# A change to a kernel

A Trainium2 kernel in raw Bass. Each change is traced through the code before it is run; then its result is given, and at the end why.

## The inputs

From the reference program:

~~~python
D_MODEL = 1024
BATCH = 1
SEQ = 512
DEPTH = 1
HEAD_DIM = 64
FOX_HEADS = 8
SWA_Q_HEADS = 8
SWA_KV_HEADS = 2
SWA_GROUP = SWA_Q_HEADS // SWA_KV_HEADS
WINDOW = 128
Q_BLOCK = 128
ROPE_THETA = 10000.0
D_FF = -(-8 * D_MODEL // (3 * 256)) * 256
DEEPNORM_ALPHA = (2 * DEPTH) ** 0.25
DEEPNORM_BETA = (8 * DEPTH) ** -0.25
LN_EPS = 1e-5
FOX_W = FOX_HEADS * HEAD_DIM
SWA_QW = SWA_Q_HEADS * HEAD_DIM
SWA_KVW = SWA_KV_HEADS * HEAD_DIM
IN_COLS = 3 * FOX_W + FOX_HEADS + SWA_QW + 2 * SWA_KVW + 2 * D_MODEL
kernel_name = "fox_swa_sink_gated_hybrid_deepnorm"
_drawn_inputs = setup_inputs
def setup_inputs(seed: int = 0) -> dict:
    key = jax.random.key(seed)
    ks = jax.random.split(key, 16)
    L = DEPTH
    nrm = jax.random.normal
    x = nrm(ks[0], (BATCH, SEQ, D_MODEL), jnp.float32)
    col_scale = jnp.concatenate([
        jnp.ones((2 * FOX_W,), jnp.float32),
        jnp.full((FOX_W,), DEEPNORM_BETA, jnp.float32),
        jnp.ones((FOX_HEADS + SWA_QW + SWA_KVW,), jnp.float32),
        jnp.full((SWA_KVW,), DEEPNORM_BETA, jnp.float32),
        jnp.ones((2 * D_MODEL,), jnp.float32)])
    w_in = nrm(ks[1], (L, D_MODEL, IN_COLS), jnp.float32) * (D_MODEL ** -0.5) * col_scale
    b_forget = 1.0 + 0.1 * nrm(ks[2], (L, FOX_HEADS), jnp.float32)
    attn_sinks = 0.5 * nrm(ks[3], (L, SWA_Q_HEADS), jnp.float32)
    w_o_fox = nrm(ks[4], (L, FOX_W, D_MODEL), jnp.float32) * (FOX_W ** -0.5)
    w_o_swa = nrm(ks[5], (L, SWA_QW, D_MODEL), jnp.float32) * (SWA_QW ** -0.5)
    w_out = nrm(ks[6], (L, D_MODEL, D_MODEL), jnp.float32) * (D_MODEL ** -0.5) * DEEPNORM_BETA
    ln1_g = 1.0 + 0.02 * nrm(ks[7], (L, D_MODEL), jnp.float32)
    ln1_b = 0.02 * nrm(ks[8], (L, D_MODEL), jnp.float32)
    w_gate = nrm(ks[9], (L, D_MODEL, D_FF), jnp.float32) * (D_MODEL ** -0.5)
    w_up = nrm(ks[10], (L, D_MODEL, D_FF), jnp.float32) * (D_MODEL ** -0.5)
    w_down = nrm(ks[11], (L, D_FF, D_MODEL), jnp.float32) * (D_FF ** -0.5) * DEEPNORM_BETA
    ln2_g = 1.0 + 0.02 * nrm(ks[12], (L, D_MODEL), jnp.float32)
    ln2_b = 0.02 * nrm(ks[13], (L, D_MODEL), jnp.float32)
    return {"x": x, "w_in": w_in, "b_forget": b_forget, "attn_sinks": attn_sinks,
            "w_o_fox": w_o_fox, "w_o_swa": w_o_swa, "w_out": w_out,
            "ln1_g": ln1_g, "ln1_b": ln1_b, "w_gate": w_gate, "w_up": w_up,
            "w_down": w_down, "ln2_g": ln2_g, "ln2_b": ln2_b}
def setup_inputs(seed=0):
    import zlib
    import numpy as np
    out = dict(_drawn_inputs(seed))
    spreads = {}
    factors = {'b_forget': 64.0,
     'attn_sinks': 31.676,
     'ln1_g': 2.756,
     'ln1_b': 2.87,
     'ln2_g': 8.362,
     'ln2_b': 7.942}
    for name, (base, spread) in spreads.items():
        noise = np.random.default_rng([zlib.crc32(name.encode()), seed]).standard_normal(out[name].shape)
        drawn = base * np.exp(spread * noise) if base else spread * noise
        out[name] = __import__('jax').numpy.asarray(drawn.astype(out[name].dtype))
    for name, factor in factors.items():
        out[name] = (out[name] * factor).astype(out[name].dtype)
    return out
~~~

## The kernel

This version passes the check below. Parts that the changes do not touch are left out, as marked.

~~~python
from contextlib import ExitStack
import numpy as np
import concourse.bass as bass
from concourse import mybir
ALU = mybir.AluOpType
ACT = mybir.ActivationFunctionType
F32 = mybir.dt.float32
F32R = mybir.dt.float32r
BF16 = mybir.dt.bfloat16
AX_X = mybir.AxisListType.X
P = 128
SEQ = 512
D = 1024
D_FF = 2816
HD = 64
HEADS = 8
FOX_W = HEADS * HD
KV_W = 2 * HD
# ... lines 19 to 22 left out
TB = SEQ // P
KC = D // P
FT = D_FF // P
N_QS = (0, 1, 4, 5)
N_VK = (2, 3)
N_QF = 6
N_KF = 10
N_V = 14
N_G = 18
# ... lines 32 to 46 stand in the diff
PAIRS = FT // 2
PARTS = 6
A11, A21, A12, A22, D5, S6 = range(PARTS)
S7, S3 = A21, D5
W11, W12, W22, W21 = range(4)
T1, T3, T2, T4 = range(4)
BX, BY, BZ = 4, 6, 2
PRODUCTS = ((D5, True, T1, BZ, True), (A11, False, W11, BX, True), (S3, False, W22, BZ, False),
            (S6, True, T2, BX, False), (A12, False, W21, BY, True), (S7, True, T3, BX, False),
            (A22, True, T4, BX, False))
M5, M1, M3, M6, M2, M7, M4 = range(len(PRODUCTS))
ITEMS = len(PRODUCTS) * PAIRS
RING = 8
DN_RAW = 4
# ... lines 61 to 67 left out
VK_BANKS = slice(1, 5)
K_BANK = 7
C_BANK = 0
V_BANKS = (2, 3, 4, 7)
# ... lines 72 to 77 stand in the diff
    return [a for a in range(UNITS) if unit_step(a) + stage == n]
def proj_bank(n):
    if n in N_QS:
# ... lines 81 to 96 left out
def half(g):
    return slice(g * HD, (g + 1) * HD)
def bias_rows(g):
    return slice((1 - g) * HD, (1 - g) * HD + 32)
# ... lines 101 to 111 stand in the diff
        def at(name, kb, shape, dt=F32):
            return nc.alloc_sbuf_tensor_at(name, shape, dt, offset=base + int(kb * 1024))
        def sem(name):
            return ctx.enter_context(nc.semaphore(name))
        xh = at("xh", 0, [P, KC, SEQ], F32R)
# ... lines 117 to 128 stand in the diff
        kl_s = at("kl_s", 52, [P, SEQ], F32R)
        v_s = at("v_s", 54, [P, TB, 2, 2 * HD], F32R)
        rope1 = [at("rope1_even", 58, [P, SEQ]), at("rope1_odd", 134, [P, SEQ])]
        rope2 = at("rope2", 60, [P, SEQ])
        rope3 = at("rope3", 62, [P, SEQ])
        gates = at("gates", 32, [P, KC, 2, SEQ])
        hTh = at("hTh", 32, [P, KC, SEQ], F32R)
        hTl = at("hTl", 48, [P, KC, SEQ], F32R)
# ... lines 137 to 146 left out
        parts = at("parts", 80, [P, PAIRS, PARTS * 2 * P])
# ... lines 148 to 154 left out
        mt1 = at("mt1", 136, [P, SEQ])
        mt2 = at("mt2", 138, [P, SEQ])
        mg = at("mg", 140, [P, 2, SEQ])
# ... lines 158 to 164 stand in the diff
        bias_l32 = at("bias_l32", 191.5, [32, SEQ])
        tri = at("tri", 195.5, [P, P])
        ones = at("ones", 196, [P, P])
        stack = at("stack", 196.5, [P, TB, 64])
# ... lines 169 to 188 left out
        tw = nc.dram_tensor("tw", (PAIRS, 4, P, 512), F32, kind="Internal").ap()
        ps = ctx.enter_context(nc.psum_tensor("ps", [P, 8, 512], F32))
# ... lines 191 to 195 left out
        slab_landed = [sem(f"slab_landed{r}") for r in range(RAW)]
        cs_landed = sem("cs_landed")
        cs_tok_landed = sem("cs_tok_landed")
        late_landed = [sem(f"late_landed{k}") for k in range(len(LATE))]
# ... lines 200 to 207 left out
        hi_ready = sem("hi_ready")
        lo_ready = sem("lo_ready")
        slab_done = sem("slab_done")
# ... lines 211 to 268 left out
        ln_left = sem("ln_left")
        ln_right = sem("ln_right")
        hT_done = sem("hT_done")
# ... lines 272 to 281 stand in the diff
        item_hi = sem("item_hi")
        item_ready = sem("item_ready")
        item_done = sem("item_done")
# ... lines 285 to 287 left out
        def slot(ring, n, width=D):
            start = slot_start(n)
            return ring[:, start:start + width]
        def slot_start(n):
            return 2 * D + KC // 2 * VK_W if n == N_VK[1] else n % SPL * D
        def raw_of(n):
            if n < FIRST:
                return first_raw[:, n, 0:width_of(n)]
            return raw[:, (n % RAW) * D:(n % RAW + 1) * D]
        def ready(n):
            return n + 1 if n < N_FF else n + 1 - len(LATE)
        def landed_count(n):
            late = sum(m % RAW == n % RAW for m in LATE if m < n)
            return 16 * ((n - FIRST) // RAW + 1 - late)
        def width_of(n):
            return KC // 2 * VK_W if n in N_VK else D
        def item_part(e):
            p, i = divmod(e, PAIRS)
            return parts[:, i, PRODUCTS[p][0] * 2 * P:(PRODUCTS[p][0] + 1) * 2 * P]
        def item_raw(e):
            return raw[:, e % DN_RAW * 512:(e % DN_RAW + 1) * 512]
        def item_slot(ring, e):
            return ring[:, item_offset(e):item_offset(e) + 512]
        block = ctx.enter_context(nc.Block())
        @block.sync
        def _(sp):
            def load(n):
                if n < FIRST:
                    src = vk_slabs[n - N_VK[0]]
                    sp.dma_start(first_raw[:, n, 0:width_of(n)], src).then_inc(first_landed[n], 16)
                else:
                    sp.dma_start(raw[:, (n % RAW) * D:(n % RAW + 1) * D], slabs[n - 2])\
                        .then_inc(slab_landed[n % RAW], 16)
            for c in range(KC):
                sp.dma_start(x_raw[:, c, :], xT[c]).then_inc(x_landed[c], 16)
# ... lines 323 to 327 left out
            sp.dma_start(cs[:, :, :], rope).then_inc(cs_landed, 16)
            for n in range(2, FIRST + RAW):
                load(n)
                if n == 2:
                    sp.dma_start(cs_tok[:, :, :, :], rope_tok).then_inc(cs_tok_landed, 16)
            def load_ring(first, end):
                with sp.Fori(0, (end - first) // RAW) as i:
                    for r in range(RAW):
                        n = first + r
                        sp.wait_ge(lo_ready, i * RAW + ready(n) - RAW)
                        sp.dma_start(raw[:, (n % RAW) * D:(n % RAW + 1) * D],
                                     slabs[bass.ds(i * RAW + (n - 2), 1)].rearrange("a p n -> (a p) n"))\
                            .then_inc(slab_landed[n % RAW], 16)
            load_ring(FIRST + RAW, N_FF - len(LATE))
            for k in range(len(LATE)):
                n = N_FF - len(LATE) + k
                sp.wait_ge(lo_ready, ready(n) - RAW)
                load(n)
# ... lines 346 to 360 stand in the diff
                for q in range(2):
                    sp.wait_ge((ln_left, ln_right)[q], TB + t + 1)
                    cols = slice(512 * q, 512 * q + 512)
                    sp.dma_start(out[t * P:(t + 1) * P, cols], res[:, t, cols]).then_inc(out_landed, 16)
            sp.wait_ge(out_landed, 16 * 2 * TB)
        @block.gpsimd
        def _(pool):
# ... lines 368 to 370 left out
            pool.memset(stack[:, :, :], 1.0).then_inc(consts_made, 1)
# ... lines 372 to 384 left out
            pool.dma_start(sel_sb[:, :], sel).then_inc(small_landed, 16)
            pool.dma_start(bf_sb[:, :], b_forget.partition_broadcast(P)).then_inc(small_landed, 16)
            pool.dma_start(sink_sb[:, :], sinks.partition_broadcast(P)).then_inc(small_landed, 16)
            for k in range(len(N_QS)):
                pool.wait_ge(rope_rot, k + 1)
                if k == 0:
                    pool.wait_ge(cs_landed, 16)
# ... lines 392 to 397 stand in the diff
            pool.dma_start(ln1p[:, 1, :], ln1_b.partition_broadcast(P)).then_inc(res_landed, 16)
            def right_half(k):
                r = res[:, k % TB, D // 2:D]
                b = (ln1p, ln2p)[k // TB][:, 1, D // 2:D]
# ... lines 402 to 442 stand in the diff
                pool.tensor_tensor(part(i, S3), part(i, S6), part(i, A12), ALU.add).then_inc(s3_made, 1)
            pool.wait_ge(ln2_landed, 32)
            pool.wait_ge(ln_right, RIGHT_BY_POOL[-1])
            right_half(RIGHT_BY_POOL[-1])
        @block.scalar
        def _(act):
            def slab_hi(n):
                if n < FIRST:
                    act.wait_ge(first_landed[n], 16)
                else:
                    act.wait_ge(slab_landed[n % RAW], landed_count(n))
                    act.wait_ge(slab_done, n - SPL + 1)
                act.activation(slot(sh, n, width_of(n)), raw_of(n), ACT.Copy).then_inc(hi_ready, 1)
            def late_slab_hi(k):
                act.wait_ge(late_landed[k], 16)
                act.activation(late_sh[:, k, :], late_raw[:, k, :], ACT.Copy).then_inc(late_hi, 1)
            def rope_rotate(n, k):
                b = proj_bank(n)
                act.wait_ge(slab_done, n + 1)
# ... lines 462 to 562 left out
            def h_hi(t):
                act.wait_ge(hT_done, t + 1)
                for q in range(2):
                    src = ps[:, WOUT_BANKS[t][q], :].rearrange("p (c k) -> p c k", c=4)
# ... lines 567 to 584 left out
            for n in range(1, N_WOUT + KC - WOUT_TAIL + 1):
# ... lines 586 to 617 left out
                    if n == m + 1 + (k >= 2):
                        rope_split(m, k)
                if N_WO < n <= N_WOUT:
# ... lines 621 to 678 stand in the diff
                    if e == M7 * PAIRS + RING + 5 * (k - TB):
                        rstd_root(k)
# ... lines 681 to 684 left out
        def _(dve):
            def slab_lo(n):
                dve.wait_ge(hi_ready, ready(n))
                w = width_of(n)
                dve.tensor_tensor(slot(sl, n, w), raw_of(n), slot(sh, n, w).bitcast(F32),
                                  ALU.subtract).then_inc(lo_ready, 1)
            def late_slab_lo(k):
                dve.wait_ge(late_hi, k + 1)
                low(late_sl[:, k, :], late_raw[:, k, :], late_sh[:, k, :]).then_inc(late_lo, 1)
            def low(dst, src, hi):
                return dve.tensor_tensor(dst, src, hi.bitcast(F32), ALU.subtract)
            def rope_cosine(n, k):
                dve.wait_ge(slab_done, n + 1)
# ... lines 698 to 701 left out
                dve.scalar_tensor_tensor(out=rope1[k % 2][:, :], in0=ps[:, proj_bank(n), :],
                                         scalar=SCALE, in1=cs[:, 0, :],
                                         op0=ALU.mult, op1=ALU.mult).then_inc(rope_cos, 1)
            def rope_add(k):
                dve.wait_ge(rope_sin, k + 1)
                dve.wait_ge(rope_cos, k + 1)
                dve.tensor_tensor(rope1[k % 2][:, :], rope1[k % 2][:, :], rope3[:, :], ALU.add).then_inc(rope_sum, 1)
# ... lines 709 to 855 left out
            def take_o(a):
                j, g = unit_place(a)
                dst = o_s if a < 8 else o_f
# ... lines 859 to 917 left out
            def root_end(k):
                _, _, r, y = (rstd[:, k % 2, q:q + 1] for q in range(4))
# ... lines 920 to 947 left out
            def to_variance(t):
                first, second = residual(t, 0), residual(t, 1)
                statistics(t, 0, first)
                variance(t, statistics(t, 1, second))
            def h_lo(t):
                tok = slice(t * P, (t + 1) * P)
                for q in range(2):
                    dve.wait_ge(hT_hi, 2 * t + q + 1)
                    src = ps[:, WOUT_BANKS[t][q], :].rearrange("p (c q) -> p c q", c=4)
# ... lines 957 to 1028 left out
            scale_both(2)
            to_variance(3)
            centre_both(3)
# ... lines 1032 to 1060 stand in the diff
                if before:
                    dve.wait_ge(bank_taken, before)
                else:
# ... lines 1064 to 1071 left out
            def take_bank(p, b):
# ... lines 1073 to 1084 left out
                else:
                    into_residual(2 + b, 0, BX + b, ALU.add, 0)
            def take_product(p):
                dve.wait_ge(item_done, PAIRS * (p + 1))
                for b in range(2):
                    take_bank(p, b)
# ... lines 1091 to 1101 stand in the diff
                    take_product(e // PAIRS - 1)
                if e == M4 * PAIRS + 3:
                    dve.wait_ge(block0_done, 1)
                    take_bank(M7, 0)
                    dve.wait_ge(item_done, PAIRS * (M7 + 1))
# ... lines 1107 to 1130 left out
            dve.wait_ge(item_done, ITEMS)
# ... lines 1132 to 1136 left out
        def _(pe):
# ... lines 1138 to 1201 left out
            def values(a):
                _, g = unit_place(a)
# ... lines 1204 to 1206 left out
                for kb, (col, w) in enumerate(key_regions(a)):
                    v = v_s[:, kb, g, :] if a < 8 else v_f[:, kb, a - 8, :]
                    for part in (pth, ptl):
                        last = pe.matmul(ps[:, O_BANK, kb * P:kb * P + w], v, part[:, col:col + w],
                                         start=(kb == 0 and part is pth), stop=(kb == TB - 1 and part is ptl),
                                         skip_group_check=True)
                last.then_inc(pv_done, 1)
            def cumulative():
                pe.wait_ge(fg_dve, 14)
                pe.wait_ge(qk_taken, 8)
                pe.matmul(ps[:, C_BANK, 0:TB * HEADS], tri[:, :], fg[:, 9, :], start=True, stop=False,
                          skip_group_check=True)
# ... lines 1219 to 1250 left out
            def slab(n, between):
# ... lines 1252 to 1255 left out
                if n in N_VK:
                    for t in range(TB):
                        dst = ps[:, VK_BANKS.start + t, 0:VK_W]
# ... lines 1259 to 1286 left out
            def first_slabs():
                for c in range(KC):
                    for n in range(2):
                        dst = ps[:, proj_bank(n), :]
# ... lines 1291 to 1332 left out
            def by_blocks(n0, first, count, lhs, banks, slab_wait, hook, signal_slabs):
                end = first + count - 1
                for t in range(TB):
# ... lines 1336 to 1339 left out
                    for c, q in order:
# ... lines 1341 to 1345 left out
                        if signal_slabs and t == TB - 1:
                            if q == 1:
                                last.then_inc(slab_done, 1)
                        elif c == end:
                            last.then_inc(block_done, 1)
            for c in range(KC - WOUT_TAIL):
                n = N_WOUT + c
                pe.wait_ge(lo_ready, n + 1)
# ... lines 1354 to 1361 left out
                last.then_inc(slab_done, 1)
            def turn_h(t):
# ... lines 1364 to 1368 left out
                last.then_inc(hT_done, 1)
            def wait_wout(c):
                pe.wait_ge(lo_ready, N_WOUT + c + 1)
# ... lines 1372 to 1377 left out
            by_blocks(N_WOUT, KC - WOUT_TAIL, WOUT_TAIL, merged, WOUT_BANKS, wait_wout, between_wout, True)
            def ff_slab(n, f, w, tokens, signal):
                for c in range(KC):
                    last = mm3(ps[:, FF_BANKS[f % 2][w], tokens], *cut(n, c * P, (c + 1) * P),
                               hTh[:, c, tokens], hTl[:, c, tokens], start=(c == 0), stop=(c == KC - 1))
                if signal:
                    last.then_inc(slab_done, 1)
# ... lines 1385 to 1390 stand in the diff
                elif r == 2:
                    turn_h(3)
# ... lines 1393 to 1405 stand in the diff
                dst = ps[:, bank + b, :]
                tok = slice(b * P, (b + 1) * P)
                lh, ll = ah[:, e % RING, tok], al[:, e % RING, tok]
                rh, rl = item_slot(sh, e), item_slot(sl, e)
                start, stop = first and i == 0, i == PAIRS - 1
# ... lines 1411 to 1417 stand in the diff
                    elif p == M2:
                        pe.wait_ge(ff_done, FT)
                    elif p == M7:
# ... lines 1421 to 1426 left out
                if b == 1:
                    last.then_inc(item_done, 1)
# ... lines 1429 to 1456 left out
def lay_out_slabs(w_in, w_o_fox, w_o_swa, w_out, w_gate, w_up, w_down):
    cols = np.cumsum([FOX_W, FOX_W, FOX_W, HEADS, FOX_W, KV_W, KV_W, D, D])
    qf, kf, vf, fl, qs, ks, vs, gf, gs = np.split(w_in, cols[:-1], axis=1)
    def by_columns(w):
        n = w.shape[1] // P
        return w.reshape(KC, P, n, P).transpose(2, 1, 0, 3).reshape(n, P, D)
    qs = qs.reshape(D, 2, 4, HD).transpose(0, 2, 1, 3).reshape(D, FOX_W)
    os_ = w_o_swa.reshape(2, 4, HD, D).transpose(1, 0, 2, 3).reshape(FOX_W, D)
    qs = by_columns(qs)
    v = vf.reshape(4, 2, P, FOX_W).transpose(0, 2, 1, 3).reshape(4, P, D)
    gates = np.stack([by_columns(gf), by_columns(gs)], axis=1).reshape(16, P, D)
# ... lines 1468 to 1489 stand in the diff
        "sel": head_selector(),
        "b_forget": np.ascontiguousarray(a["b_forget"][0]),
        "sinks": np.ascontiguousarray(a["attn_sinks"][0]),
        "ln1_g": np.ascontiguousarray(a["ln1_g"][0]),
# ... lines 1494 to 1504 left out
~~~

## The check

Each version is built for the chip and then run in the instruction-level simulator with its race detector on. The run must end, and the outputs must be finite and agree with the reference within bounds. A version can fail by a data race, a semaphore race, a deadlock, NaN or inf, wrong values, a read of memory that it has not written, or a refusal by the build. The simulator fills memory that was never written with NaN and refuses most reads of bytes that still belong to an earlier tile.

## Change 1, to the kernel above

~~~diff
--- before.py
+++ after.py
@@ -32,15 +32,15 @@
 N_WO = 34
 N_WOUT = 42
 N_FF = 50
-N_DN = N_FF + 2 * FT
-SLABS = N_DN
+FF_PLAIN = 2
+N_SEVEN = FT - FF_PLAIN
 VK_W = 2 * KV_W + HEADS
 FIRST = 4
 HALF_AFTER = (0, 3)
 RAW = 2
 SPL = 4
 AHEAD = SPL - 1
-LATE = tuple(range(N_FF, N_FF + 4))
+LATE = tuple(range(N_FF, N_FF + 2 * FF_PLAIN))
 LATE_STEP = N_WOUT + 1
 PART = (slice(0, D // 2), slice(D // 2, D))
 WOUT_TAIL = 4
@@ -72,6 +72,16 @@
 O_BANK = 1
 WOUT_BANKS = ((6, 7), (0, 1), (2, 3), (4, 5))
 FF_BANKS = ((6, 7), (0, 1))
+P1, P5, P6, P2, P7, P3, P4 = range(1, 8)
+SEVEN = 7
+X_BANK = (2, 4)
+YZ_BANK = (3, 5)
+HALF = SEQ // 2
+V5, V6, V7 = range(3)
+RAW_A11, RAW_S1, RAW_S3, RAW_A12, RAW_A22, RAW_BLOCKS = range(6)
+W_SLOT = {P1: 0, P5: 1, P6: 2, P7: 3, P2: 4, P3: 5, P4: 6}
+SPLITS = ((RAW_A11, 0, 2, P5), (RAW_S1, 2, 1, P6), (RAW_S3, 3, 2, P7), (RAW_A12, 5, 2, P4))
+ITEM_SLOT = (7, 0, 1, 2, 4, 3, 5, 6)
 def unit_step(a):
     return 6 + a if a < 8 else 19 + a - 8
 def units_at(n, stage):
@@ -101,11 +111,11 @@
 def zero_rows(g):
     return slice((1 - g) * HD + 32, (1 - g) * HD + HD)
 def item_offset(e):
-    return (N_DN + e // 2) % SPL * D + e % 2 * 512
+    return ITEM_SLOT[e % RING] * 512
 def unit_place(a):
     u = a % 8
     return u // 2, u % 2
-def program(nc, xT, x, slabs, vk_slabs, wdn, rope, rope_tok, sel, b_forget, sinks, ln1_g, ln1_b, ln2_g, ln2_b, out):
+def program(nc, xT, x, slabs, vk_slabs, gu, wdn, rope, rope_tok, sel, b_forget, sinks, ln1_g, ln1_b, ln2_g, ln2_b, out):
     ctx = ExitStack()
     with ctx:
         base = -(-nc.sbuf_base // 64) * 64
@@ -117,12 +127,13 @@
         xl = at("xl", 16, [P, KC, SEQ], F32R)
         mh = at("mh", 0, [P, KC, SEQ], F32R)
         ml = at("ml", 16, [P, KC, SEQ], F32R)
-        stage = at("stage", 0, [P, 4, 512])
-        tsum = at("tsum", 8, [P, 4, 512])
+        vt = at("vt", 0, [P, 3, 2, KC // 2, HALF], F32R)
         ah = at("ah", 0, [P, RING, 2 * P], F32R)
         al = at("al", 8, [P, RING, 2 * P], F32R)
-        sg = at("sg", 16, [P, 2, SEQ])
-        ln2p = at("ln2p", 20, [P, 2, D])
+        sg = at("sg", 24, [P, 2, SEQ])
+        zt = at("zt", 28, [P, 2, HALF])
+        up2 = at("up2", 30, [P, 2, HALF])
+        ln2p = at("ln2p", 32, [P, 2, D])
         x_raw = at("x_raw", 32, [P, KC, SEQ])
         q_s = at("q_s", 32, [P, HEADS, SEQ], F32R)
         kh_s = at("kh_s", 48, [P, 2, SEQ], F32R)
@@ -158,7 +169,9 @@
         late_sh = at("late_sh", 88, [P, len(LATE), D], F32R)
         late_sl = at("late_sl", 104, [P, len(LATE), D], F32R)
         late_raw = at("late_raw", 120, [P, len(LATE), D])
+        hT_f = at("hT_f", 120, [P, KC, SEQ])
         raw = at("raw", 151, [P, RAW * D])
+        raw_f = [at("raw_f_even", 149, [P, RAW_BLOCKS, 512]), at("raw_f_odd", 191.5, [P, RAW_BLOCKS, 512])]
         sh = at("sh", 159, [P, SPL * D + 64], F32R)
         sl = at("sl", 175.25, [P, SPL * D + 64], F32R)
         cs = at("cs", 191.5, [P, 2, SEQ])
@@ -272,10 +285,26 @@
         hT_hi = sem("hT_hi")
         hT_ready = sem("hT_ready")
         silu_done = sem("silu_done")
+        hT_kept = sem("hT_kept")
+        v_sum = sem("v_sum")
+        v_hi_made = sem("v_hi_made")
+        v_lo_made = sem("v_lo_made")
+        column_landed = [sem(f"column_landed{r}") for r in range(2)]
+        s13_made = [sem(f"s13_made{r}") for r in range(2)]
+        s2_made = sem("s2_made")
+        s4_made = sem("s4_made")
+        split_hi = sem("split_hi")
+        split_lo = sem("split_lo")
+        product_done = sem("product_done")
+        x_kept = sem("x_kept")
+        z_kept = sem("z_kept")
+        up2_made = sem("up2_made")
+        gate_made = sem("gate_made")
         ff_done = sem("ff_done")
-        stage_landed = sem("stage_landed")
-        t_summed = sem("t_summed")
-        t_stored = sem("t_stored")
+        t_copied = sem("t_copied")
+        t_first = sem("t_first")
+        t_second = sem("t_second")
+        t_made = sem("t_made")
         part_made = sem("part_made")
         s3_made = sem("s3_made")
         item_landed = [sem(f"item_landed{r}") for r in range(DN_RAW)]
@@ -346,15 +375,21 @@
                 if k == 0:
                     sp.wait_ge(slab_done, N_WOUT)
                 sp.dma_start(late_raw[:, k, :], slabs[LATE[k] - 2]).then_inc(late_landed[k], 16)
-            load_ring(LATE[-1] + 1, SLABS)
+            for k in range(N_SEVEN):
+                if k == 0:
+                    sp.wait_ge(lo_ready, N_FF)
+                elif k == 1:
+                    sp.wait_ge(hT_done, TB)
+                else:
+                    sp.wait_ge(split_lo, 4 * (k - 1))
+                sp.dma_start(raw_f[k % 2][:, :, :], gu[k][:, 0:RAW_BLOCKS, :]).then_inc(column_landed[k % 2], 16)
             for e in range(ITEMS):
                 p, i = divmod(e, PAIRS)
                 _, summed, w, _, _ = PRODUCTS[p]
                 if e == 0:
-                    sp.wait_ge(t_stored, 16 * PAIRS)
-                if e < DN_RAW:
-                    sp.wait_ge(lo_ready, ready(N_DN - 2) + e // 2)
-                else:
+                    sp.wait_ge(t_made, 16 * PAIRS)
+                    sp.wait_ge(split_lo, 4 * (N_SEVEN - 1))
+                if e >= DN_RAW:
                     sp.wait_ge(item_ready, e - DN_RAW + 1)
                 sp.dma_start(item_raw(e), (tw if summed else wdn)[i, w]).then_inc(item_landed[e % DN_RAW], 16)
             for t in range(TB):
@@ -392,6 +427,23 @@
                 else:
                     pool.wait_ge(rope_sum, k)
                 pool.tensor_tensor(rope3[:, :], rope2[:, :], cs[:, 1, :], ALU.mult).then_inc(rope_sin, 1)
+            def flat(a):
+                return a.rearrange("q (a b) n -> q a (b n)", b=2)
+            def t_sums(i):
+                pool.dma_start(flat(tw[i]), flat(wdn[i])).then_inc(t_copied, 16)
+                pool.wait_ge(t_copied, 16 * (i + 1))
+                pool.dma_start(flat(tw[i, T1:T3 + 1]), flat(wdn[i, W12:W22 + 1]), accum_op=ALU.add,
+                               max_dma_last_dim=4096).then_inc(t_first, 16)
+                pool.wait_ge(t_first, 16 * (i + 1))
+                pool.dma_start(flat(tw[i, T2:T2 + 1]), flat(tw[i, T1:T1 + 1]), accum_op=ALU.add,
+                               max_dma_last_dim=4096).then_inc(t_second, 16)
+                pool.wait_ge(t_second, 16 * (i + 1))
+                pool.dma_start(flat(tw[i, T4:T4 + 1]), flat(tw[i, T2:T2 + 1]), accum_op=ALU.add,
+                               max_dma_last_dim=4096).then_inc(t_made, 16)
+            T_FIRST = 7
+            pool.wait_ge(slab_done, N_QF)
+            for i in range(T_FIRST):
+                t_sums(i)
             pool.wait_ge(pv_done, UNITS)
             pool.dma_start(res[:, :, :], x.rearrange("(t p) d -> p t d", p=P)).then_inc(res_landed, 16)
             pool.dma_start(ln1p[:, 0, :], ln1_g.partition_broadcast(P)).then_inc(res_landed, 16)
@@ -402,41 +454,19 @@
                 pool.wait_ge(ln_scaled, RIGHT_BY_POOL.index(k) + 1)
                 pool.tensor_tensor(r, r, b, ALU.add).then_inc(ln_right, 1)
             pool.wait_ge(res_landed, 48)
+            for i in range(T_FIRST, PAIRS):
+                t_sums(i)
             for k in RIGHT_BY_POOL[:-1]:
                 right_half(k)
-            pool.wait_ge(slab_done, N_FF)
+            for k in range(N_SEVEN):
+                pool.wait_ge(column_landed[k % 2], 16 * (k // 2 + 1))
+                pool.dma_start(raw_f[k % 2][:, RAW_S1:RAW_S3 + 1, :], gu[k][:, RAW_BLOCKS:, :], accum_op=ALU.add)\
+                    .then_inc(s13_made[k % 2], 16)
+            pool.wait_ge(product_done, SEVEN * N_SEVEN)
             pool.dma_start(ln2p[:, 0, :], ln2_g.partition_broadcast(P)).then_inc(ln2_landed, 16)
             pool.dma_start(ln2p[:, 1, :], ln2_b.partition_broadcast(P)).then_inc(ln2_landed, 16)
-            def load_stage(i):
-                pool.dma_start(stage[:, :, :], wdn[i].rearrange("q p n -> p q n")).then_inc(stage_landed, 16)
-            def weight_sums(i):
-                pool.wait_ge(stage_landed, 16 * (i + 1))
-                if i:
-                    pool.wait_ge(t_stored, 16 * i)
-                pool.tensor_tensor(tsum[:, T1:T3 + 1, :], stage[:, W11:W12 + 1, :], stage[:, W12:W22 + 1, :], ALU.add)\
-                    .then_inc(t_summed, 1)
-                pool.wait_ge(t_summed, 3 * i + 1)
-                pool.tensor_tensor(tsum[:, T2, :], tsum[:, T1, :], stage[:, W22, :], ALU.add).then_inc(t_summed, 1)
-                pool.wait_ge(t_summed, 3 * i + 2)
-                pool.tensor_tensor(tsum[:, T4, :], tsum[:, T2, :], stage[:, W21, :], ALU.add).then_inc(t_summed, 1)
-                pool.wait_ge(t_summed, 3 * i + 3)
-                pool.dma_start(tw[i].rearrange("q p n -> p q n"), tsum[:, :, :]).then_inc(t_stored, 16)
-                if i + 1 < PAIRS:
-                    load_stage(i + 1)
             def part(i, k):
                 return parts[:, i, k * 2 * P:(k + 1) * 2 * P]
-            def hidden_sums(i):
-                pool.wait_ge(ff_done, 2 * i + 2)
-                pool.tensor_tensor(part(i, D5), part(i, A21), part(i, A22), ALU.subtract).then_inc(part_made, 1)
-                pool.wait_ge(part_made, 3 * i + 1)
-                pool.tensor_tensor(part(i, S6), part(i, D5), part(i, A11), ALU.subtract).then_inc(part_made, 1)
-                pool.tensor_tensor(part(i, S7), part(i, A11), part(i, A21), ALU.subtract).then_inc(part_made, 1)
-            load_stage(0)
-            weight_sums(0)
-            for i in range(PAIRS):
-                if i + 1 < PAIRS:
-                    weight_sums(i + 1)
-                hidden_sums(i)
             pool.wait_ge(part_made, 3 * PAIRS)
             for i in range(PAIRS):
                 pool.wait_ge(item_ready, M5 * PAIRS + i + 1)
@@ -621,58 +651,110 @@
                     m = n - 1 - N_WO
                     act.wait_ge(merge_sum, m + 1)
                     act.activation(mh[:, m, :], mg[:, m % 2, :], ACT.Copy).then_inc(merge_hi, 1)
+            def keep_h(t, q):
+                act.wait_ge(hT_ready, t + 1)
+                src = ps[:, WOUT_BANKS[t][q], :].rearrange("p (c k) -> p c k", c=4)
+                act.activation(hT_f[:, 4 * q:4 * q + 4, t * P:(t + 1) * P], src, ACT.Copy).then_inc(hT_kept, 1)
+            def silu(f):
+                if f < FF_PLAIN:
+                    act.wait_ge(slab_done, N_FF + 2 * f + 1)
+                    act.activation(sg[:, f % 2, :], ps[:, FF_BANKS[f % 2][0], :], ACT.Silu).then_inc(silu_done, 1)
+                else:
+                    act.wait_ge(gate_made, f - FF_PLAIN + 1)
+                    act.activation(sg[:, f % 2, :], sg[:, f % 2, :], ACT.Silu).then_inc(silu_done, 1)
+            def v_hi_of(j, src, dst):
+                act.wait_ge(v_sum, j)
+                act.activation(dst, src, ACT.Copy).then_inc(v_hi_made, 1)
+            def column_hi(k, u):
+                first, at_slot, blocks, user = SPLITS[u]
+                if u == 0:
+                    act.wait_ge(s13_made[k % 2], 16 * (k // 2 + 1))
+                elif u == 1:
+                    act.wait_ge(s2_made, k + 1)
+                elif u == 3:
+                    act.wait_ge(s4_made, k + 1)
+                if k:
+                    act.wait_ge(product_done, SEVEN * (k - 1) + user)
+                elif u == 0:
+                    act.wait_ge(slab_done, N_FF)
+                act.activation(sh[:, 512 * at_slot:512 * (at_slot + blocks)],
+                               raw_f[k % 2][:, first:first + blocks, :].rearrange("p b n -> p (b n)"), ACT.Copy)\
+                    .then_inc(split_hi, 1)
+            def keep_x(k, q):
+                if q == 0:
+                    act.wait_ge(ff_done, k + 1)
+                act.wait_ge(product_done, SEVEN * k + (P6 if q else P1))
+                act.activation(sg[:, k % 2, q * HALF:(q + 1) * HALF], ps[:, X_BANK[k % 2], 0:HALF], ACT.Copy)\
+                    .then_inc(x_kept, 1)
+            def keep_z(k):
+                act.wait_ge(product_done, SEVEN * k + P5)
+                if k >= 2:
+                    act.wait_ge(up2_made, k - 1)
+                act.activation(zt[:, k % 2, :], ps[:, YZ_BANK[k % 2], HALF:SEQ], ACT.Copy).then_inc(z_kept, 1)
+            def item_split(e):
+                p, i = divmod(e, PAIRS)
+                if p == M5:
+                    act.wait_ge(part_made, 3 * i + 1)
+                if e == M1 * PAIRS:
+                    act.wait_ge(part_made, 3 * PAIRS)
+                if p == M3:
+                    act.wait_ge(s3_made, i + 1)
+                if e == 0:
+                    act.wait_ge(product_done, SEVEN * (N_SEVEN - 1) + P5)
+                elif e < RING:
+                    act.wait_ge(product_done, SEVEN * (N_SEVEN - 1) + max(e, P5))
+                else:
+                    act.wait_ge(item_done, e - RING + 1)
+                act.activation(ah[:, e % RING, :], item_part(e), ACT.Copy)
+                act.wait_ge(item_landed[e % DN_RAW], 16 * (e // DN_RAW + 1))
+                act.activation(item_slot(sh, e), item_raw(e), ACT.Copy).then_inc(item_hi, 1)
             for k in range(2):
                 rstd_root(k)
                 scale_right(k)
             h_hi(0)
             rstd_root(2)
             h_hi(1)
+            keep_h(0, 0)
             scale_right(2)
+            keep_h(0, 1)
+            keep_h(1, 0)
+            keep_h(1, 1)
             rstd_root(3)
+            column_hi(0, 0)
             h_hi(2)
             h_hi(3)
-            def silu(f):
-                act.wait_ge(slab_done, N_FF + 2 * f + 1)
-                act.activation(sg[:, f % 2, :], ps[:, FF_BANKS[f % 2][0], :], ACT.Silu).then_inc(silu_done, 1)
-            for r in range(4):
-                if r % 2:
-                    silu(r // 2)
-                slab_hi(N_FF + r + 4)
-            with act.Fori(1, FT // 2 - 1) as i:
-                for r in range(4):
-                    m = N_FF + r + AHEAD + 1
-                    if r % 2:
-                        fi = r // 2
-                        act.wait_ge(slab_done, i * 4 + (N_FF + r))
-                        act.wait_ge(ff_done, i * 2 + (fi - 1))
-                        act.activation(sg[:, fi, :], ps[:, FF_BANKS[fi][0], :], ACT.Silu).then_inc(silu_done, 1)
-                    act.wait_ge(slab_landed[m % RAW], i * (16 * 4 // RAW) + landed_count(m))
-                    act.wait_ge(slab_done, i * 4 + (m - SPL + 1))
-                    act.activation(slot(sh, m), raw_of(m), ACT.Copy).then_inc(hi_ready, 1)
-            def item_split(e):
-                p, i = divmod(e, PAIRS)
-                if e == 0:
-                    act.wait_ge(t_stored, 16 * PAIRS)
-                if p == M5:
-                    act.wait_ge(part_made, 3 * i + 1)
-                if e == M1 * PAIRS:
-                    act.wait_ge(part_made, 3 * PAIRS)
-                if p == M3:
-                    act.wait_ge(s3_made, i + 1)
-                if e < RING:
-                    act.wait_ge(slab_done, N_DN - SPL + 1 + e // 2)
-                else:
-                    act.wait_ge(item_done, e - RING + 1)
-                act.activation(ah[:, e % RING, :], item_part(e), ACT.Copy)
-                act.wait_ge(item_landed[e % DN_RAW], 16 * (e // DN_RAW + 1))
-                act.activation(item_slot(sh, e), item_raw(e), ACT.Copy).then_inc(item_hi, 1)
-            for r in range(4):
-                if r % 2:
-                    f = FT - 2 + r // 2
-                    act.wait_ge(ff_done, f - 1)
-                    silu(f)
-                item_split(2 * r)
-                item_split(2 * r + 1)
+            for t in (2, 3):
+                for q in range(2):
+                    keep_h(t, q)
+            v_hi_of(1, hT_f[:, 0:4, 0:HALF], vt[:, V5, 0, :, :])
+            v_hi_of(3, hT_f[:, 4:8, HALF:SEQ], vt[:, V6, 0, :, :])
+            silu(0)
+            column_hi(0, 1)
+            v_hi_of(3, hT_f[:, 0:4, HALF:SEQ], vt[:, V7, 0, :, :])
+            column_hi(0, 2)
+            act.wait_ge(slab_done, N_FF + 2 * FF_PLAIN)
+            v_hi_of(4, hT_f[:, 4:8, 0:HALF], hTh[:, 0:4, HALF:SEQ])
+            silu(1)
+            for k in range(N_SEVEN - 1):
+                column_hi(k, 3)
+                keep_x(k, 0)
+                keep_z(k)
+                column_hi(k + 1, 0)
+                keep_x(k, 1)
+                column_hi(k + 1, 1)
+                column_hi(k + 1, 2)
+                silu(k + FF_PLAIN)
+            k = N_SEVEN - 1
+            column_hi(k, 3)
+            keep_x(k, 0)
+            keep_z(k)
+            item_split(0)
+            keep_x(k, 1)
+            for e in range(1, 6):
+                item_split(e)
+            silu(FT - 1)
+            item_split(6)
+            item_split(7)
             for e in range(RING, ITEMS):
                 item_split(e)
                 for k in (TB, TB + 1):
@@ -1032,29 +1114,79 @@
             scale_both(3)
             h_lo(2)
             h_lo(3)
+            def v_sums(j):
+                b11, b12 = hT_f[:, 0:4, 0:HALF], hT_f[:, 0:4, HALF:SEQ]
+                b21, b22 = hT_f[:, 4:8, 0:HALF], hT_f[:, 4:8, HALF:SEQ]
+                if j == 0:
+                    dve.wait_ge(hT_kept, 2 * TB)
+                    dve.tensor_tensor(b11, b11, b12, ALU.subtract).then_inc(v_sum, 1)
+                elif j == 1:
+                    dve.wait_ge(v_sum, 1)
+                    dve.tensor_tensor(b12, b22, b12, ALU.subtract).then_inc(v_sum, 1)
+                elif j == 2:
+                    dve.wait_ge(v_sum, 2)
+                    dve.scalar_tensor_tensor(out=b22, in0=b11, scalar=-1.0, in1=b22, op0=ALU.mult,
+                                             op1=ALU.subtract).then_inc(v_sum, 1)
+                else:
+                    dve.wait_ge(v_sum, 3)
+                    dve.scalar_tensor_tensor(out=b21, in0=b22, scalar=-1.0, in1=b21, op0=ALU.mult,
+                                             op1=ALU.subtract).then_inc(v_sum, 1)
+            def v_low(j, src, hi, lo):
+                dve.wait_ge(v_hi_made, j)
+                low(lo, src, hi).then_inc(v_lo_made, 1)
+            def column_lo(k, u):
+                first, at_slot, blocks, _ = SPLITS[u]
+                dve.wait_ge(split_hi, 4 * k + u + 1)
+                cols = slice(512 * at_slot, 512 * (at_slot + blocks))
+                low(sl[:, cols], raw_f[k % 2][:, first:first + blocks, :].rearrange("p b n -> p (b n)"), sh[:, cols])\
+                    .then_inc(split_lo, 1)
+            def s2(k):
+                r = raw_f[k % 2]
+                dve.wait_ge(split_lo, 4 * k + 1)
+                dve.tensor_tensor(r[:, RAW_S1, :], r[:, RAW_S1, :], r[:, RAW_A11, :], ALU.add).then_inc(s2_made, 1)
+            def s4(k):
+                r = raw_f[k % 2]
+                dve.wait_ge(split_lo, 4 * k + 3)
+                dve.wait_ge(s2_made, k + 1)
+                dve.tensor_tensor(r[:, RAW_A12, :], r[:, RAW_S1, :], r[:, RAW_A12, :], ALU.add).then_inc(s4_made, 1)
+            def up_right(k):
+                dve.wait_ge(product_done, SEVEN * k + P7)
+                dve.wait_ge(z_kept, k + 1)
+                if k >= 2:
+                    dve.wait_ge(ff_done, k + 1)
+                dve.tensor_tensor(up2[:, k % 2, :], zt[:, k % 2, :], ps[:, X_BANK[k % 2], 0:HALF], ALU.add)\
+                    .then_inc(up2_made, 1)
+            def gate(k):
+                dve.wait_ge(product_done, SEVEN * k + P3)
+                dve.wait_ge(x_kept, 2 * k + 2)
+                dve.tensor_tensor(sg[:, k % 2, :], sg[:, k % 2, :], ps[:, YZ_BANK[k % 2], :], ALU.add)\
+                    .then_inc(gate_made, 1)
             def hidden(f):
                 dve.wait_ge(silu_done, f + 1)
-                dve.wait_ge(slab_done, N_FF + 2 * f + 2)
-                dve.tensor_tensor(parts[:, f // 2, 512 * (f % 2):512 * (f % 2) + 512], sg[:, f % 2, :],
-                                  ps[:, FF_BANKS[f % 2][1], :], ALU.mult).then_inc(ff_done, 1)
-            for r in range(4):
-                if r % 2:
-                    hidden(r // 2)
-                slab_lo(N_FF + r + 4)
-            with dve.Fori(1, FT // 2 - 1) as i:
-                for r in range(4):
-                    m = N_FF + r + AHEAD + 1
-                    if r % 2:
-                        fi = r // 2
-                        dve.wait_ge(silu_done, i * 2 + (fi + 1))
-                        dve.wait_ge(slab_done, i * 4 + (N_FF + r + 1))
-                        dve.tensor_tensor(parts[:, bass.ds(i, 1), 512 * fi:512 * fi + 512], sg[:, fi:fi + 1, :],
-                                          ps[:, FF_BANKS[fi][1]:FF_BANKS[fi][1] + 1, :], ALU.mult)\
-                            .then_inc(ff_done, 1)
-                    dve.wait_ge(hi_ready, i * 4 + ready(m))
-                    low(slot(sl, m), raw_of(m), slot(sh, m)).then_inc(lo_ready, 1)
+                h = parts[:, f // 2, 512 * (f % 2):512 * (f % 2) + 512]
+                if f < FF_PLAIN:
+                    dve.wait_ge(slab_done, N_FF + 2 * f + 2)
+                    dve.tensor_tensor(h, sg[:, f % 2, :], ps[:, FF_BANKS[f % 2][1], :], ALU.mult).then_inc(ff_done, 1)
+                else:
+                    k = f - FF_PLAIN
+                    dve.wait_ge(up2_made, k + 1)
+                    dve.scalar_tensor_tensor(out=h[:, HALF:SEQ], in0=up2[:, k % 2, :], scalar=-1.0,
+                                             in1=sg[:, k % 2, HALF:SEQ], op0=ALU.mult, op1=ALU.mult)
+                    dve.wait_ge(product_done, SEVEN * k + P4)
+                    dve.scalar_tensor_tensor(out=h[:, 0:HALF], in0=ps[:, X_BANK[k % 2], 0:HALF], scalar=-1.0,
+                                             in1=sg[:, k % 2, 0:HALF], op0=ALU.mult, op1=ALU.mult).then_inc(ff_done, 1)
+            def part(i, k):
+                return parts[:, i, k * 2 * P:(k + 1) * 2 * P]
+            def hidden_sums(i):
+                dve.wait_ge(ff_done, 2 * i + 2)
+                dve.tensor_tensor(part(i, D5), part(i, A21), part(i, A22), ALU.subtract).then_inc(part_made, 1)
+                dve.wait_ge(part_made, 3 * i + 1)
+                dve.tensor_tensor(part(i, S6), part(i, D5), part(i, A11), ALU.subtract).then_inc(part_made, 1)
+                dve.tensor_tensor(part(i, S7), part(i, A11), part(i, A21), ALU.subtract).then_inc(part_made, 1)
             def item_low(e):
                 dve.wait_ge(item_hi, e + 1)
+                if e == 0:
+                    dve.wait_ge(product_done, SEVEN * (N_SEVEN - 1) + P6)
                 low(al[:, e % RING, :], item_part(e), ah[:, e % RING, :])
                 low(item_slot(sl, e), item_raw(e), item_slot(sh, e)).then_inc(item_ready, 1)
             def into_residual(t, q, bank, sign, before):
@@ -1091,11 +1223,49 @@
             def taken_statistics(k, q, n):
                 dve.wait_ge(bank_taken, n)
                 return signal(dve.bn_stats(stats[:, k % 2, 6 * q:6 * q + 6], res[:, k % TB, columns(q)]))
-            for r in range(4):
-                if r % 2:
-                    hidden(FT - 2 + r // 2)
-                item_low(2 * r)
-                item_low(2 * r + 1)
+            column_lo(0, 0)
+            v_sums(0)
+            v_sums(1)
+            v_sums(2)
+            v_low(1, hT_f[:, 0:4, 0:HALF], vt[:, V5, 0, :, :], vt[:, V5, 1, :, :])
+            v_sums(3)
+            s2(0)
+            v_low(2, hT_f[:, 4:8, HALF:SEQ], vt[:, V6, 0, :, :], vt[:, V6, 1, :, :])
+            hidden(0)
+            column_lo(0, 1)
+            v_low(3, hT_f[:, 0:4, HALF:SEQ], vt[:, V7, 0, :, :], vt[:, V7, 1, :, :])
+            column_lo(0, 2)
+            s4(0)
+            hidden(1)
+            v_low(4, hT_f[:, 4:8, 0:HALF], hTh[:, 0:4, HALF:SEQ], hTl[:, 0:4, HALF:SEQ])
+            for k in range(N_SEVEN - 1):
+                if k:
+                    hidden(k + FF_PLAIN - 1)
+                column_lo(k, 3)
+                column_lo(k + 1, 0)
+                s2(k + 1)
+                if k % 2 == 0:
+                    hidden_sums(k // 2)
+                column_lo(k + 1, 1)
+                up_right(k)
+                column_lo(k + 1, 2)
+                gate(k)
+                s4(k + 1)
+            k = N_SEVEN - 1
+            hidden(FT - 2)
+            column_lo(k, 3)
+            for e in range(2):
+                item_low(e)
+            up_right(k)
+            item_low(2)
+            item_low(3)
+            gate(k)
+            item_low(4)
+            item_low(5)
+            hidden(FT - 1)
+            hidden_sums(PAIRS - 1)
+            item_low(6)
+            item_low(7)
             for e in range(RING, ITEMS):
                 item_low(e)
                 if e <= M7 * PAIRS + RING - 2 and e % PAIRS == RING - 2 and e > PAIRS:
@@ -1385,6 +1555,7 @@
             pe.wait_ge(hT_ready, 2)
             for r in range(4):
                 pe.wait_ge(late_lo, r + 1)
+                pe.wait_ge(hT_kept, r + 1)
                 ff_slab(N_FF + r, r // 2, r % 2, slice(0, 2 * P), False)
                 if r == 0:
                     turn_h(2)
@@ -1393,13 +1564,48 @@
             pe.wait_ge(hT_ready, 4)
             for r in range(4):
                 ff_slab(N_FF + r, r // 2, r % 2, slice(2 * P, SEQ), True)
-            with pe.Fori(1, FT // 2) as i:
-                for r in range(4):
-                    n = N_FF + r
-                    pe.wait_ge(lo_ready, i * 4 + ready(n))
-                    if r % 2 == 0:
-                        pe.wait_ge(ff_done, i * 2 + (r // 2 - 1))
-                    ff_slab(n + SPL, r // 2, r % 2, slice(0, SEQ), True)
+            left, right = slice(0, HALF), slice(HALF, SEQ)
+            upper, lower = slice(0, KC // 2), slice(KC // 2, KC)
+            def product(p, bank, cols, bh, bl, start):
+                for c in range(KC // 2):
+                    w = slice(W_SLOT[p] * 512 + c * P, W_SLOT[p] * 512 + (c + 1) * P)
+                    dst = ps[:, bank, cols]
+                    pe.matmul(dst, sh[:, w], bh[:, c, :], start=start and c == 0, stop=False, skip_group_check=True)
+                    pe.matmul(dst, sl[:, w], bh[:, c, :], start=False, stop=False, skip_group_check=True)
+                    last = pe.matmul(dst, sh[:, w], bl[:, c, :], start=False, stop=c == KC // 2 - 1,
+                                     skip_group_check=True)
+                last.then_inc(product_done, 1)
+            def column(i, r, first):
+                x, yz = X_BANK[r], YZ_BANK[r]
+                pe.wait_ge(split_lo, i * 8 + (4 * r + 1))
+                pe.wait_ge(ff_done, i * 2 + (r + 1))
+                product(P1, x, left, hTh[:, upper, left], hTl[:, upper, left], True)
+                if first:
+                    pe.wait_ge(v_lo_made, 1)
+                product(P5, yz, right, vt[:, V5, 0, :, :], vt[:, V5, 1, :, :], True)
+                pe.wait_ge(split_lo, i * 8 + (4 * r + 2))
+                pe.wait_ge(x_kept, i * 4 + (2 * r + 1))
+                if first:
+                    pe.wait_ge(v_lo_made, 2)
+                product(P6, x, left, vt[:, V6, 0, :, :], vt[:, V6, 1, :, :], False)
+                pe.wait_ge(split_lo, i * 8 + (4 * r + 3))
+                pe.wait_ge(z_kept, i * 2 + (r + 1))
+                product(P2, yz, left, hTh[:, lower, left], hTl[:, lower, left], False)
+                pe.wait_ge(x_kept, i * 4 + (2 * r + 2))
+                if first:
+                    pe.wait_ge(v_lo_made, 3)
+                product(P7, x, left, vt[:, V7, 0, :, :], vt[:, V7, 1, :, :], False)
+                pe.wait_ge(split_lo, i * 8 + (4 * r + 4))
+                product(P3, yz, right, hTh[:, lower, right], hTl[:, lower, right], False)
+                pe.wait_ge(up2_made, i * 2 + (r + 1))
+                if first:
+                    pe.wait_ge(v_lo_made, 4)
+                product(P4, x, left, hTh[:, upper, right], hTl[:, upper, right], False)
+            for r in range(2):
+                column(0, r, r == 0)
+            with pe.Fori(1, N_SEVEN // 2) as i:
+                for r in range(2):
+                    column(i, r, False)
             def item(p, i, b):
                 e = p * PAIRS + i
                 _, _, _, bank, first = PRODUCTS[p]
@@ -1411,7 +1617,11 @@
                 if b == 0:
                     pe.wait_ge(item_ready, e + 1)
                 if i == 0:
-                    if p == M3:
+                    if p == M5:
+                        pe.wait_ge(ff_done, FT - 1)
+                    elif p == M1:
+                        pe.wait_ge(ff_done, FT)
+                    elif p == M3:
                         pe.wait_ge(bank_taken, 1 + b)
                     elif p == M6:
                         pe.wait_ge(bank_taken, 3 + b)
@@ -1468,22 +1678,26 @@
     wo = by_columns(np.concatenate([w_o_fox, os_]))
     ff = np.stack([by_columns(w_gate), by_columns(w_up)], axis=1).reshape(2 * FT, P, D)
     slabs = np.concatenate([qs, by_columns(qf), by_columns(kf), v, gates, wo,
-                            w_out.reshape(KC, P, D), ff])
+                            w_out.reshape(KC, P, D), ff[0:2 * FF_PLAIN]])
+    a11, a12 = (ff[2 * FF_PLAIN::2, :, q * 512:(q + 1) * 512] for q in range(2))
+    a21, a22 = (ff[2 * FF_PLAIN + 1::2, :, q * 512:(q + 1) * 512] for q in range(2))
+    gu = np.stack([a11, a22, a21, a12, a22, a21, a11], axis=2)
     vk = np.concatenate([vs, ks, fl], axis=1).reshape(2, KC // 2, P, VK_W).transpose(0, 2, 1, 3)
     vk = vk.reshape(2, P, KC // 2 * VK_W)
     halves = w_down.reshape(PAIRS, 2, P, 2, 512)
     wdn = np.stack([halves[:, 0, :, 0], halves[:, 0, :, 1], halves[:, 1, :, 1], halves[:, 1, :, 0]], axis=1)
-    return np.ascontiguousarray(slabs), np.ascontiguousarray(vk), np.ascontiguousarray(wdn)
+    return tuple(np.ascontiguousarray(a) for a in (slabs, vk, gu, wdn))
 def kernel(**inputs):
     import concourse.bacc as bacc
     from concourse.bass_utils import run_bass_kernel_spmd
     a = {k: np.asarray(v) for k, v in inputs.items()}
-    slabs, vk, wdn = lay_out_slabs(*(a[k][0] for k in ("w_in", "w_o_fox", "w_o_swa", "w_out", "w_gate", "w_up", "w_down")))
+    slabs, vk, gu, wdn = lay_out_slabs(*(a[k][0] for k in ("w_in", "w_o_fox", "w_o_swa", "w_out", "w_gate", "w_up", "w_down")))
     arrays = {
         "xT": np.ascontiguousarray(a["x"][0].T.reshape(KC, P, SEQ)),
         "x": np.ascontiguousarray(a["x"][0]),
         "slabs": slabs,
         "vk_slabs": vk,
+        "gu": gu,
         "wdn": wdn,
         "rope": rope_table(),
         "rope_tok": rope_table_by_token(),
~~~

### Trace

1. The hunks, in order.
   - Constants: `FF_PLAIN = 2`, `N_SEVEN = 20`, product indices P1..P4 = 1..7, `X_BANK`, `YZ_BANK`, `W_SLOT`, `SPLITS`, `ITEM_SLOT`.
   - Buffers: `vt`, `sg`, `zt`, `up2` and `ln2p` at 0..40 KiB; `hT_f` at 120; `raw_f` at 149 and 191.5.
   - Semaphores: stage ones go; column, product and kept ones come.
   - SP: loads of `gu` columns, new item waits.
   - Pool: `t_sums` in DRAM, accumulating DMAs for S1 and S3.
   - ACT: `keep_h`, column splits, `keep_x`, `keep_z`.
   - DVE: V sums, low parts, `s2`, `s4`, `up_right`, `gate`, and `hidden_sums` from Pool.
   - PE: `column` replaces the gate/up loop; item bank waits.
   - Host: `gu`, shorter `slabs`.

2. Is the algebra right? `gu` blocks are a11, a22, a21, a12, a22, then a21, a11. The accumulate gives S1 = a22+a21, S3 = a21+a11. `s2` gives S2 = S1+a11, `s4` gives S4 = S2+a12. `v_sums` give V5 = b11-b12, V7 = b22-b12, V6 = b12-b11-b22, T4 = b11+b22-b12-b21.
   - Gate left is P1+P2 = a11·b11+a12·b21.
   - Gate right is P1+P6+P5+P3: a11 gets b12, a12 gets b22, a21 and a22 cancel.
   - `up2` is P1+P5+P6+P7 = -(a21·b12+a22·b22).
   - X after P4 is -(a21·b11+a22·b21). Both `scalar=-1.0` undo the sign.
   
   Slots match: u=0 puts A11, S1 in 0, 1; u=1 S2 in 2; u=2 S3, A12 in 3, 4; u=3 S4, A22 in 5, 6, as `W_SLOT` says.

3. Are the PSUM flags right? P1 starts X; P6, P7, P4 add on the same columns. P5 starts YZ on the right half, and per the Trainium skill's PSUM page that clears the whole bank's bits on those quadrants. So P2, with `start` False on the left columns, overwrites, and P3 adds to P5. That is what `gate` needs.

4. Can an engine read a bank while PE writes it?
   - `keep_x(k,0)` reads X after P1; P6 waits `x_kept` 2k+1.
   - `keep_z` reads YZ after P5; P2 waits `z_kept` k+1.
   - `keep_x(k,1)` precedes P7 through `x_kept` 2k+2.
   - `up_right` precedes P4 through `up2_made`.
   - Column k waits `ff_done` k+1, which is `hidden(k)`, column k-2's last reader of the X bank; `gate(k-2)`, the last reader of YZ, precedes it on DVE.
   - Columns 0 and 1 reuse banks 2..5 of `turn_h`; `ff_done` 1 follows `v_sums(0)`, which waits `hT_kept` 8.
   - Banks 6, 7, 0, 1 are guarded by `hT_kept, r + 1`.

5. Weights in SBUF. The load of column k waits `split_lo` 4(k-1), all four splits of k-2. The accumulate waits `column_landed`, and `column_hi(k,0)` waits `s13_made`. One load per parity is in flight, so 16·(k//2+1) is unambiguous. `s2` writes S1 after `split_lo` 4k+1, when both readers are finished; `s4` writes A12 after 4k+3. Slot reuse waits the right product: P5, P6, P7, P4. Column 0 waits `lo_ready` 50 and `slab_done` 50.

6. `raw_f_odd` covers 191.5..201.5, over `cs`, `tri`, `ones` and `stack`. Its first load waits `hT_done` 4, after the attention and the last transpose. What lies at 149..151 and above 197.5 is left out; the lines shown place nothing live there.

7. The low addresses. `vt` is 3·2·4·256·4 = 24 KiB, then `sg` to 28, `zt` to 30, `up2` to 32. These overlay `mh`/`ml`, whose output matmuls precede the last two transposes, `turn_h(2)` and `turn_h(3)`. `hT_f` (120..136) equals `late_raw`, and PE needs late slabs split; the DVE lines placing `late_slab_lo` are left out. T4 goes over `hTh[:, 0:4, HALF:SEQ]` after `slab_done` 54, the end of the plain slabs. `parts` pair 1 reaches `late_sh`, but `hidden(2)` waits product 7. Pair 6 is the first over `hT_f`, long after `v_low(4)`. `ln2p` over `hTh` waits product 140.

8. `sg`, `zt`, `up2` reuse. `keep_x(k,0)` waits `ff_done` k+1, `keep_z` waits `up2_made` k-1, `up_right` waits `ff_done` k+1. Each names the reader two columns back.

9. Could the start deadlock? ACT's `column_hi(0,0)` stands before `h_hi(2)` and waits for Pool, whose `right_half` calls come first. The latest of those, `right_half(2)`, needs `scale_right(2)`, already issued on ACT. SP's column 0 needs only `lo_ready`. No cycle. `keep_h(1,1)` before `rstd_root(3)` needs `h_lo(1)`, which is not printed after line 1028 and so lies in the earlier, omitted part.

10. Trip k=0: ACT splits (0,3), keeps x and z, splits (1,0), keeps x, splits (1,1), (1,2), then `silu(2)`. DVE lowers (0,3), (1,0), does `s2(1)`, sums pair 0 with `ff_done` 2 already there, lowers (1,1), then `up_right`, (1,2), `gate`, `s4(1)`. PE's P6 needs `x_kept` 1, P7 `x_kept` 2, P3 `split_lo` 4. `silu(2)` needs `gate_made` 1, and `gate` needs split (1,2), issued earlier on ACT. A middle trip, k=9, has `hidden(10)` needing product 63 and column 10 needing `ff_done` 11, which that hidden gives. It advances.

11. The tail, k=19. Item 0 takes slot 7, unused by columns, after product 135; `ah` overlays V5, free after P5. Items 1..7 take slots 0, 1, 2, 4, 3, 5, 6 and wait `max(e, P5)`, which matches P1, P5, P6, P2, P7, P3, P4. `al` overlays V6 and `item_low(0)` waits P6. Item loads overwrite the even buffer after `split_lo` 76, column 18's last; column 19 is in the odd one. ACT items 4 and 5 need `item_ready` 1 and 2, given before DVE's `up_right(19)` and behind no blocked wait. `silu(21)` needs `gate(19)`, which stands after `item_low(3)` only. M5 on banks 2, 3 waits `ff_done` 21 (column 18); M1 on 4, 5 waits 22.

12. Is `t_sums` ordered? Copy, then T1/T3, T2, T4, each after the full count of the one before, heeding the skill's warning that an accumulate's destination is unguarded. tw0 = W11+W12, tw1 = W12+W22, tw2 = W22+T1, tw3 = W21+T2, as before. Of `t_made`, SP waits only for the total 176. They are issued from GpSimd, which accumulation requires.

13. `hidden_sums` on DVE: pair k/2 needs `ff_done` k+2, given by `hidden(k+1)` at the same trip's head, or before the loop for k=0. S6 waits D5; S7 overwrites A21 after D5 is done. The total of 33 is intact for Pool and ACT.

14. No fault is found. The riskiest new access is the item ring over column 19's operands, closed by `max(e, P5)` and the P6 wait. What remains open is the omitted layout near 149 and above 197.5, and accuracy of a second fast product. The forecast is a pass.

Verdict before the run: it passes the check (chance of passing: 80 in 100).

### Result

The version passed the check. It also gave the right result on a Trainium2 chip.

## Why change 1 passed

A near version failed with a data race:

~~~text
PsumBankConflict: PSUM bank conflict (core 0): Activation READ(ps) and the earlier DVE READ(ps) both use PSUM bank 6, partitions 0-31, and nothing orders them: the earlier instruction is DVE instruction #439 and engine Activation is only synchronized with DVE instructions through #438.
Prior Instruction I-2876 : DVE TensorTensor wait:S[hT_hi]>=1 out=[dt.float32r@hTl_71_set:[[4096, 128], [512, 4], [1, 128]]] in=[dt.float32@ps_set+3072:[[4096, 128], [1, 512]], dt.float32@hTh_70_set:[[4096, 128], [512, 4], [1, 128]]] op=AluOpType.subtract 
[cut]
~~~

From that version to this one:

~~~diff
--- before.py
+++ after.py
@@ -653,4 +653,5 @@
                     act.activation(mh[:, m, :], mg[:, m % 2, :], ACT.Copy).then_inc(merge_hi, 1)
             def keep_h(t, q):
+                act.wait_ge(hT_ready, t + 1)
                 src = ps[:, WOUT_BANKS[t][q], :].rearrange("p (c k) -> p c k", c=4)
                 act.activation(hT_f[:, 4 * q:4 * q + 4, t * P:(t + 1) * P], src, ACT.Copy).then_inc(hT_kept, 1)
@@ -717,7 +718,7 @@
             scale_right(2)
             keep_h(0, 1)
-            rstd_root(3)
             keep_h(1, 0)
             keep_h(1, 1)
+            rstd_root(3)
             column_hi(0, 0)
             h_hi(2)
@@ -1589,4 +1590,5 @@
                 product(P6, x, left, vt[:, V6, 0, :, :], vt[:, V6, 1, :, :], False)
                 pe.wait_ge(split_lo, i * 8 + (4 * r + 3))
+                pe.wait_ge(z_kept, i * 2 + (r + 1))
                 product(P2, yz, left, hTh[:, lower, left], hTl[:, lower, left], False)
                 pe.wait_ge(x_kept, i * 4 + (2 * r + 2))
@@ -1595,5 +1597,4 @@
                 product(P7, x, left, vt[:, V7, 0, :, :], vt[:, V7, 1, :, :], False)
                 pe.wait_ge(split_lo, i * 8 + (4 * r + 4))
-                pe.wait_ge(z_kept, i * 2 + (r + 1))
                 product(P3, yz, right, hTh[:, lower, right], hTl[:, lower, right], False)
                 pe.wait_ge(up2_made, i * 2 + (r + 1))
~~~

Banks 6 and 7 hold block 0's transposed h, and two engines read it there. DVE's `h_lo` subtracts out of `ps[:, WOUT_BANKS[t][q], :]`; the new ACT `keep_h` copies the same banks to `hT_f`. DVE starts each half after `hT_hi`, which the name and the printed `h_hi`/`h_lo` code tie to ACT's earlier read, so ACT can reach `keep_h(0, 0)` while `h_lo(0)` is still reading bank 6. The line that holds is `act.wait_ge(hT_ready, t + 1)`.

The near version lacked it, and its message names both reads. The earlier one is a DVE TensorTensor subtract waiting `hT_hi`>=1, from `ps_set+3072` (3072/512 = bank 6) into `hTl`. The later one is an Activation READ of bank 6, likely `keep_h(0, 0)`. ACT was synchronized only through DVE #438, the read was #439.

The rule comes from the message and from the Trainium skill's PSUM page: two engines on one bank and quadrant collide, reads against reads included. The increment of `hT_ready` is left out; likely it follows `h_lo`'s reads. Of the changed lines only this wait can order that pair: `keep_h(0, 0)` stands before `rstd_root(3)` in both versions, and the `z_kept` lines are PE's.

In the columns, ACT's reads of X and YZ are separated from PE by `x_kept` and `z_kept`. The near version waited for `z_kept` only after P2, which writes the bank that `keep_z` reads; the message does not report that pair.

The trace in hindsight. No step closed the deciding pair. Step 4 asked "Can an engine read a bank while PE writes it?" and so skipped ACT reading beside DVE; step 9 met the wait only in passing ("needs `h_lo(1)`") when testing for deadlock. Steps 3, 5, 8, 10 and 11 recount correctly.

Step 7 is loose in "`hidden(2)` waits product 7": its first write waits `up2_made` 1 and `silu_done` 3, so product 6 through `gate`; only the second waits 7. Both writes fall at 86..88 KiB, below `late_sh`, which `hidden(3)` is the first to reach. The place is safe because PE issues `product` after the plain slabs.

Steps 6, 7 and 9 rested on left-out lines (layout, late-slab splits, `RIGHT_BY_POOL`). The pass settles those doubts for this run, along with step 14's accuracy doubt.

To carry over. When a change adds a second engine's copy out of a PSUM bank, check that it waits for the other engine's read of that bank as well as for the matmul write, since two reads collide too.
